# A change to a kernel

A Trainium2 kernel in raw Bass. Each change is traced through the code before it is run; then its result is given, and at the end why.

## The inputs

From the reference program:

~~~python
D_MODEL = 1024
BATCH = 1
SEQ = 512
DEPTH = 1
DEC_BATCH = 8
DEC_SEQ = 8
PAST_LEN = 256
PAGE_SIZE = 128
N_HEADS = 8
N_KV = 2
GROUP = N_HEADS // N_KV
HEAD_DIM = 64
ATTN_W = N_HEADS * HEAD_DIM
KV_W = N_KV * HEAD_DIM
CMP_LEN = 32
CMP_STRIDE = 16
SEL_LEN = 64
N_SEL = 8
WINDOW = 512
Q_BLOCK = 128
FORCE_BONUS = 1000.0
CONV_CH = D_MODEL // 2
CONV_WIDTH = 31
D_FF = 2816
FFN_CONV_WIDTH = 3
IN_W = ATTN_W + 6 * KV_W + 3 * N_HEADS + 2 * CONV_CH + 2 * D_MODEL
EPS = 1e-6
NEG = -1e30
TINY = 1e-30
kernel_name = "nsa_conformer_gated_hybrid_step"
~~~

The reference program's inputs, by name, type and shape:

~~~text
x_prompt: float32 [1, 512, 1024]
x_sample: float32 [8, 8, 1024]
cache_kv: float32 [1, 20, 128, 4, 2, 64]
state_kv_win: float32 [1, 8, 256, 2, 2, 64]
state_conv: float32 [1, 8, 30, 512]
state_ffn: float32 [1, 8, 2, 5632]
page_table: int32 [8, 2]
norm_mix_pre: float32 [1, 1024]
norm_mix_post: float32 [1, 1024]
norm_ffn_pre: float32 [1, 1024]
norm_ffn_post: float32 [1, 1024]
w_in: float32 [1, 1024, 4376]
w_phi_k: float32 [1, 2048, 64]
b_phi_k: float32 [1, 64]
w_phi_v: float32 [1, 2048, 64]
b_phi_v: float32 [1, 64]
w_attn_out: float32 [1, 512, 1024]
conv_w: float32 [1, 31, 512]
conv_b: float32 [1, 512]
conv_ln_g: float32 [1, 512]
conv_ln_b: float32 [1, 512]
w_conv_out: float32 [1, 512, 1024]
w_out: float32 [1, 1024, 1024]
w_up: float32 [1, 1024, 5632]
ffn_conv_w: float32 [1, 3, 5632]
ffn_conv_b: float32 [1, 5632]
w_down: float32 [1, 2816, 1024]
~~~

## The kernel

This version passes the check below. Parts that the changes do not touch are left out, as marked.

~~~python
from contextlib import ExitStack
import concourse.bass as bass
from concourse import mybir
F32 = mybir.dt.float32
F32R = mybir.dt.float32r
BF16 = mybir.dt.bfloat16
I32 = mybir.dt.int32
ALU = mybir.AluOpType
ACT = mybir.ActivationFunctionType
AX = mybir.AxisListType
P = 128
D = 1024
KT = D // P
SEQ = 512
DB, DT = 8, 8
NS = DB * DT
NT = SEQ + NS
TT = 5
HALF = NT // 2
PAST = 256
PAGE = 128
NPG = DB * PAST // PAGE
HEADS, KVH, G, HD = 8, 2, 4, 64
# ... lines 24 to 26 left out
CC_T = SEQ + DB * PAST
NCALL = (CC_T - CL) // CS + 1
CH = 512
CT = CH // P
CW = 31
HIST = CW - 1
SB_S = HIST + DT
EXT = HIST + SEQ + DB * SB_S
FF = 2816
FT = FF // P
# ... lines 37 to 47 left out
ROWS = [P] * 4 + [NS]
# ... lines 49 to 60 left out
S_GATE = S_Q + 4
S_G1 = S_GATE + 1
S_MRG = S_G1 + KT
S_OUT = S_MRG + 2 * KT
S_UP = S_OUT + KT
# ... lines 66 to 74 left out
AHEAD = 1
def slot_dmas(s):
    if S_Q <= s < S_GATE:
        return 2
    if S_MRG <= s < S_OUT:
        return MRG_DMAS[(s - S_MRG) % 2]
    if s == S_OUT + 1:
        return MRG_DMAS[1]
    return 1
def raw_value(s):
    return 16 * sum(slot_dmas(x) for x in range(s % 2, s + 1, 2))
UNITS = [(i, r, g, c) for i in (3, 2, 1, 0) for r in range(G) for c in (1, 2) for g in range(KVH)]
UNITS += [(4 + hf, 0, g, c) for hf in range(2) for c in (0, 1, 2) for g in range(KVH)]
NU = len(UNITS)
NPAIR = NU // 2
# ... lines 90 to 95 stand in the diff
    q, _, _, c = UNITS[n]
    return (q + 1) * P if q < 4 else (DB * NCS if c == 0 else PAST + NS)
def build_layer(nc, x_prompt, x_sample, cache_kv, state_kv_win, state_conv, state_ffn, page_table,
                g_mix_pre, g_mix_post, g_ffn_pre, g_ffn_post, w_in, w_phi_k, b_phi_k, w_phi_v, b_phi_v,
# ... lines 100 to 104 left out
    with ctx:
        base = (nc.sbuf_base + 63) // 32 * 32
        def at(name, shape, dt, col):
            return nc.alloc_sbuf_tensor_at(name, shape, dt, offset=base + 4 * col)
        A = 0
        B = A + 2 * KT * NT
        C = B + 6 * 1024
        DD = C + 4 * NT
        E = DD + 6 * NT
        FV = E + TT * 768
        GK = FV + NPG * P
        H = GK + 2 * DB * PAST
        I = H + NPG * P
        J = I + 4096 + 2 * CC_T + 2 * 768
        K = J + CT * EXT + CT * NT + 8
        zh = at("zh", [P, KT, NT], F32R, A)
        zl = at("zl", [P, KT, NT], F32R, A + KT * NT)
        sq_x = at("sq_x", [P, TT, D], F32, A)
        raw = at("raw", [P, 2, 1024], F32, B)
        wh = at("wh", [P, 2, 1024], F32R, B + 2048)
        wl = at("wl", [P, 2, 1024], F32R, B + 4096)
# ... lines 126 to 148 left out
        pcT = at("pcT", [NCP, 2, HEADS, P], F32, I + 7680)
        sc = at("sc", [P, HEADS, NCP], F32, I + 9728)
        se = at("se", [P, HEADS, NCP], F32, I + 9728 + 256)
        sm = at("sm", [P, HEADS, NCP], F32, I + 9728 + 512)
        ext = at("ext", [P, CT, EXT], F32, J)
        yc = at("yc", [P, CT, NT], F32, J + CT * EXT + 8)
        lnsq = at("lnsq", [P, CT, NT], F32, J)
        lnv = at("lnv", [P, NT], F32, J + CT * NT)
        ch = at("ch", [P, CT, NT], F32R, FV)
# ... lines 158 to 173 stand in the diff
        u = at("u", [P, 2, UEXT], F32, C + 2 * FT * NT)
        U2 = C + 2 * FT * NT + (2 * UEXT + 7) // 8 * 8
        cv = at("cv", [P, 2, CEXT], F32, U2)
        hs = at("hs", [P, NT], F32, U2 + 2 * CEXT)
        ulast = at("ulast", [P, 2 * FT, 18], F32, U2 + 2 * CEXT + NT)
        assert U2 + 2 * CEXT + NT + 2 * FT * 18 <= K - TT * D
        fb = at("fb", [P, TT, D], F32, A)
        ustage = at("ustage", [18, 2 * FF], F32, A + 2 * KT * NT - 2 * FF)
        junk2 = at("junk2", [P, 4, D], F32, A + TT * D)
# ... lines 183 to 185 left out
        def small(name, shape, dt=F32):
            cols = 1
            for d in shape[1:]:
                cols *= d
            if dt == BF16:
                cols = (cols + 1) // 2
# ... lines 192 to 226 left out
        sfT = small("sfT", [P, 2 * FT, 2 * DB])
# ... lines 228 to 230 left out
        pf = ps[:, :, :].rearrange("p b n -> p (b n)")
        LO = 512 - HALF
        def pair(q, a=0, b=NT, m=P):
            return pf[0:m, 1024 * q + LO + a:1024 * q + LO + b]
# ... lines 235 to 237 left out
        hi_done = sem("hi_done")
        lo_done = sem("lo_done")
        slot_used = sem("slot_used")
# ... lines 241 to 276 left out
        gtok_ok = sem("gtok_ok")
        g1_ok = sem("g1_ok")
        ktok_t = sem("ktok_t")
        ktok_ok = sem("ktok_ok")
# ... lines 281 to 283 left out
        kv_out = sem("kv_out")
# ... lines 285 to 322 left out
        c_step = sem("c_step")
        m_attn = sem("m_attn")
        m_sig = sem("m_sig")
# ... lines 326 to 328 left out
        m_ok = sem("m_ok")
        x1_in = sem("x1_in")
        sf_in = sem("sf_in")
        gp_in = sem("gp_in")
        gf_in = sem("gf_in")
        o_ev = sem("o_ev")
        sf_t = sem("sf_t")
        sf_ok = sem("sf_ok")
        o_tile = sem("o_tile")
# ... lines 338 to 346 left out
        z2_hi = sem("z2_hi")
        z2_ok = sem("z2_ok")
# ... lines 349 to 375 left out
        xs_v = x_sample.rearrange("b t d -> (b t) d")
# ... lines 377 to 383 left out
        rawk = raw[:, :, :].rearrange("p s (k n) -> p s k n", n=P)
        whk = wh[:, :, :].rearrange("p s (k n) -> p s k n", n=P)
        wlk = wl[:, :, :].rearrange("p s (k n) -> p s k n", n=P)
# ... lines 387 to 408 stand in the diff
                return w, ext[:, c, l:l + SEQ], yc[:, c, 0:SEQ]
            return (w, ext[:, c, HIST + SEQ:EXT].rearrange("p (b t) -> p b t", t=SB_S)[:, :, l:l + DT],
                    yc[:, c, SEQ:NT].rearrange("p (b t) -> p b t", t=DT))
        block = ctx.enter_context(nc.Block())
        @block.sync
        def _(sp):
            for i in range(4):
                sp.dma_start(x[:, i, :], x_prompt[0, i * P:(i + 1) * P, :]).then_inc(x_in[i], 16)
            sp.dma_start(x[0:NS, 4, :], xs_v).then_inc(x_in[4], 16)
            def ring_free(s):
                sp.wait_ge(hi_done, s - 1)
                sp.wait_ge(lo_done, s - 1)
            def col_tile(s, v, c0, n=P):
# ... lines 422 to 424 left out
                sp.dma_start(dst, v[:, :, c0:c0 + n]).then_inc(raw_in[s % 2], 16)
# ... lines 426 to 430 left out
            for r in range(G):
                s = S_Q + r
                ring_free(s)
                for g in range(KVH):
                    c0 = (g * G + r) * HD
# ... lines 436 to 440 left out
            with sp.Fori(0, KT // 2) as i:
                for j in range(4):
# ... lines 443 to 445 left out
                    sp.wait_ge(lo_done, split)
# ... lines 447 to 463 left out
            with sp.Fori(0, FT) as i:
                for j in range(2):
# ... lines 466 to 468 left out
                    sp.wait_ge(lo_done, split)
# ... lines 470 to 476 left out
            for i in range(TT):
                sp.wait_ge(y_ok, i + 1)
                dst = y_prompt[0, i * P:(i + 1) * P, :] if i < 4 else ys_v
                sp.dma_start(dst, x1[0:ROWS[i], i, :]).then_inc(y_out, 16)
            sp.wait_ge(y_out, 16 * TT)
        @block.gpsimd
        def _(pool):
# ... lines 484 to 558 left out
            for l in range(1, CW):
# ... lines 560 to 564 left out
            for n, (q, r, g, c) in enumerate(UNITS):
                pool.wait_ge(rinv_ok, n + 1)
                gate = gtok[:, q, c * HEADS + g * G + r:c * HEADS + g * G + r + 1] if q < 4 \
# ... lines 568 to 588 stand in the diff
                pool.wait_ge(act_ok, i + 1)
                nc.gpsimd.tensor_tensor(hs[:, 0:SEQ], cv[:, 0, 0:SEQ], cv[:, 1, 0:SEQ], ALU.mult)\
                    .then_inc(h_mul, 1)
# ... lines 592 to 596 left out
            pool.wait_ge(h_ok, FT + AHEAD)
            pool.dma_start(gpost2[:, :], g_ffn_post[0].partition_broadcast(P)).then_inc(gp2_in, 16)
# ... lines 599 to 602 left out
            pool.wait_ge(kv_out, 16 * (4 * 2 + 1 + DB))
            pool.wait_ge(cst_out, 16 * (1 + DB))
            pool.wait_ge(ffn_out, 32)
        @block.scalar
        def _(act):
            for counted in (m_sig, u_ev[0], u_ev[1]):
                act.sem_inc(counted, AHEAD)
# ... lines 610 to 618 left out
            def hi(s):
                act.wait_ge(raw_in[s % 2], raw_value(s))
                if s >= 2:
                    act.wait_ge(slot_used, s - 1)
                n = KT * 24 if s == S_GATE else 1024
                nc.scalar.copy(wh[:, s % 2, 0:n], raw[:, s % 2, 0:n]).then_inc(hi_done, 1)
# ... lines 625 to 655 left out
            def state_rows_out():
                act.wait_ge(vcopy, 2 * NPG)
                act.wait_ge(cst_t, 1)
                nc.scalar.copy(cst[96:96 + HIST, 2, :], ps[0:HIST, 5, :]).then_inc(cst_ok, 1)
                for q, (_, nb) in enumerate(SEQ_GROUPS):
                    act.wait_ge(cst_t, q + 2)
                    nc.scalar.copy(cst[0:nb * SB_S, q, :], ps[0:nb * SB_S, (6, 7, 4)[q], :]).then_inc(cst_ok, 1)
# ... lines 663 to 675 left out
            def conv_products(l0, l1):
                for l in range(l0, l1):
# ... lines 678 to 683 left out
                    for part in range(2):
                        w, src, dst = tap(CT - 1, l, part)
# ... lines 686 to 736 left out
            nc.scalar.copy(gtok[:, 0:4, :], ps[:, 5, 0:96].rearrange("p (i c) -> p i c", c=24)).then_inc(gtok_ok, 1)
            nc.scalar.copy(gtok[0:NS, 4, :], ps[0:NS, 5, 96:120]).then_inc(gtok_ok, 1)
            act.wait_ge(cst_out, 16 * (1 + DB))
            cmp_exp(0)
            act.wait_ge(conv_3, CW - 1)
            for n in range(NU + 7):
# ... lines 743 to 749 left out
                if 0 <= m < NU and m % 2:
                    q, _, _, c = UNITS[m]
# ... lines 752 to 754 left out
                    if q < 4:
                        nc.scalar.copy(pT_at[m % 4][:, 0:width(m)], ps[:, 4 + m % 2, 0:width(m)]).then_inc(pt_odd, 1)
# ... lines 757 to 759 left out
                    else:
                        nc.scalar.copy(pT_at[m % 4][:, 0:PAST], ps[:, 4 + m % 2, 0:PAST]).then_inc(pt_half, 1)
                        nc.scalar.copy(pT_at[m % 4][0:NS, PAST:PAST + P], ps[0:NS, 4 + m % 2, PAST:PAST + P])\
                            .then_inc(pt_odd, 1)
                if n == 2:
                    act.wait_ge(vc_t, 1)
                    nc.scalar.copy(vcp[:, :], ps[0:NCP, 6, 256:256 + P]).then_inc(vc_ok, 1)
                    nc.scalar.copy(vcs[:, :], ps[0:DB * NCS, 6, 384:384 + P]).then_inc(vc_ok, 1)
                if n == 4:
                    hi(S_MRG + 1)
                if n == 5:
                    act.wait_ge(ktok_ok, TT)
                    act.dma_start(kvs_v, ktok[0:NS, TT - 1, 0:512]).then_inc(kv_out, 16)
                if 6 <= n < 6 + DB:
                    b = n - 6
                    act.dma_start(wins_v[b, PAST:PAST + DT, :], ktok[b * DT:(b + 1) * DT, TT - 1, 512:768])\
                        .then_inc(kv_out, 16)
# ... lines 777 to 779 left out
                for h in range(2):
                    c = n - LN_SQ[h]
                    if 0 <= c < CT:
                        act.wait_ge(ln_xc, CT * h + c + 1)
                        cols = slice(h * HALF, (h + 1) * HALF)
                        nc.scalar.activation(lnsq[:, c, cols], yc[:, c, cols], ACT.Square).then_inc(ln_sq, 1)
# ... lines 786 to 794 left out
                for q in (3, 2, 1, 0, 4, 5):
                    if n == LAST[q] + 6:
                        act.wait_ge(pv_done, LAST[q] + 1)
                        if q < 4:
                            nc.scalar.copy(oh[:, :, q * P:(q + 1) * P],
                                           ps[:, 6, :].rearrange("p (r t) -> p r t", r=G)).then_inc(oh_ok, 1)
                        else:
                            t0 = SEQ + (q - 4) * (NS // 2)
# ... lines 803 to 808 stand in the diff
                    act.wait_ge(raw_in[b], 16 * mrg_step(b) * i + mrg_raw(j + 2))
                    act.wait_ge(slot_used, 4 * i + (S_MRG + j + 1))
                    nc.scalar.copy(wh[:, b, :], raw[:, b, :]).then_inc(hi_done, 1)
                    if j % 2 == 0:
                        act.wait_ge(m_sum, 2 * i + j // 2 + AHEAD)
                        act.wait_ge(c_step, 2 * CT)
                        nc.scalar.activation(ms[:, j // 2, 0, :], pair(j // 2), ACT.Sigmoid).then_inc(m_sig, 1)
            for st in range(2, 8):
# ... lines 817 to 823 stand in the diff
                else:
                    act.wait_ge(slot_used, s_end)
                m = ROWS[i]
                nc.scalar.activation(junk_i[0:m], ps[0:m, (half * TT + i) % 8, :], ACT.Square,
                                     accum_out=ssh[0:m, half, i:i + 1]).then_inc(done, 1)
            def square_out(i):
                act.wait_ge(o_tile, i + 1)
                m = ROWS[i]
                nc.scalar.activation(hb[0:m, i, :], out_ps(i), ACT.Square, accum_out=ss[0:m, i:i + 1]).then_inc(o_sq, 1)
            def root_out(i):
                act.wait_ge(rs2_step, 2 * i + 2)
                m = ROWS[i]
                nc.scalar.activation(rstd[0:m, i:i + 1], ss[0:m, i:i + 1], ACT.Sqrt).then_inc(rs2, 1)
            def square_x1(i):
                act.wait_ge(x1_ok, i + 1)
                m = ROWS[i]
                nc.scalar.activation(hb[0:m, i, :], x1[0:m, i, :], ACT.Square,
                                     accum_out=ss[0:m, i:i + 1]).then_inc(sq3, 1)
            def root_x1(i):
# ... lines 843 to 853 stand in the diff
                if 1 <= t < 4:
                    root_out(t - 1)
                if 2 <= t < 5:
                    square_x1(t - 2)
                if t >= 3:
                    root_x1(t - 3)
            square_out(3)
# ... lines 861 to 877 stand in the diff
                    b = (S_UP + j) % 2
                    act.wait_ge(raw_in[b], 16 * i + raw_value(S_UP + j + 2))
                    act.wait_ge(slot_used, 2 * i + (S_UP + j + 1))
                    nc.scalar.copy(wh[:, b, :], raw[:, b, :]).then_inc(hi_done, 1)
                    act.wait_ge(cv_step, 6 * i + AHEAD)
                    nc.scalar.copy(u[:, j, 2:2 + SEQ], pair(j, 0, SEQ)).then_inc(u_ev[j], 1)
                    nc.scalar.copy(u[:, j, 2 + SEQ:UEXT].rearrange("p (b t) -> p b t", t=DT + 2)[:, :, 2:DT + 2],
                                   pair(j, SEQ, NT).rearrange("p (b t) -> p b t", t=DT)).then_inc(u_ev[j], 1)
                act.wait_ge(cv_step, 6 * i + 3 + AHEAD)
                nc.scalar.activation(cv[:, 0, :], cv[:, 0, :], ACT.Gelu_apprx_tanh).then_inc(act_ok, 1)
            for kc in range(FT // 2):
                hi(S_DOWN + kc + 2)
                for q in range(2 * kc, min(2 * kc + 2, 11)):
                    act.wait_ge(ul_t, q + 1)
                    nc.scalar.copy(ustage[:, q * 512:(q + 1) * 512], ps[0:18, 5 + q % 3, :]).then_inc(ul_ev, 1)
# ... lines 893 to 910 left out
        def _(dve):
            def lo(s):
                dve.wait_ge(hi_done, s + 1)
                n = KT * 24 if s == S_GATE else 1024
                nc.vector.tensor_tensor(wl[:, s % 2, 0:n], raw[:, s % 2, 0:n], wh[:, s % 2, 0:n].bitcast(F32),
                                        ALU.subtract).then_inc(lo_done, 1)
            for counted in (m_mul, m_ok, cv_step, h_ok):
                dve.sem_inc(counted, AHEAD)
# ... lines 919 to 936 left out
            for k in range(KT):
                dve.wait_ge(zhi_ok, k + 1)
                nc.vector.scalar_tensor_tensor(zl[:, k, :], pf[:, 1024 * (k % 4):1024 * (k % 4) + NT],
                                               par[:, P_GPRE + k:P_GPRE + k + 1], zh[:, k, :].bitcast(F32),
                                               ALU.mult, ALU.subtract).then_inc(z_ok, 1)
# ... lines 942 to 959 left out
            def conv_taps(done, tiles, l0, l1):
                for l in range(l0, l1):
                    for part in range(2):
                        for n, c in enumerate(tiles):
                            w, src, dst = tap(c, l, part)
                            if l == 0:
                                if part == 0 and n == 0:
                                    dve.wait_ge(hist_ok, 2 * CT)
                                    dve.wait_ge(ext0, 1)
                                    dve.wait_ge(glu_p, tiles[-1] + 1)
                                    dve.wait_ge(glu_ok, tiles[-1] + 1)
                                nc.vector.tensor_scalar(dst, src, w, par[:, P_CB + c:P_CB + c + 1], ALU.mult,
                                                        ALU.add).then_inc(done, 1)
                            else:
                                dve.wait_ge(done, (2 * (l - 1) + part) * len(tiles) + n + 1)
                                nc.vector.scalar_tensor_tensor(dst, src, w, dst, ALU.mult, ALU.add)\
                                    .then_inc(done, 1)
# ... lines 977 to 981 left out
            def cmp_soft(i):
# ... lines 983 to 987 left out
                nc.vector.tensor_tensor(sc[:, :, :], sc[:, :, :],
                                        cmax[:, :].unsqueeze(2).broadcast_to([P, HEADS, NCP]),
                                        ALU.subtract).then_inc(ce_in, 1)
            def cmp_norm(i):
                dve.wait_ge(ce_ok, i + 1)
                if i >= 1:
                    dve.wait_ge(pct_full, 2 * i)
                link(nc.vector.tensor_tensor(se[:, :, :], se[:, :, :],
                                             c01[:, 3 - i, :].unsqueeze(1).broadcast_to([P, HEADS, NCP]), ALU.mult))
                link(nc.vector.tensor_reduce(csum[:, :], se[:, :, :], AX.X, ALU.add))
                link(nc.vector.tensor_scalar(csum[:, :], csum[:, :], TINY, None, ALU.max))
                link(nc.vector.reciprocal(csum[:, :], csum[:, :]))
                link(nc.vector.tensor_tensor(cgate[:, :], csum[:, :], gtok[:, 3 - i, 0:HEADS], ALU.mult))
                nc.vector.tensor_tensor(sm[:, :, :], se[:, :, :],
                                        cgate[:, :].unsqueeze(2).broadcast_to([P, HEADS, NCP]),
                                        ALU.mult).then_inc(pc_ok, 1)
# ... lines 1004 to 1009 left out
            for s in range(S_MRG):
# ... lines 1011 to 1013 left out
                if s < S_KV:
                    past(2 * s)
                    past(2 * s + 1)
                    if s % 2:
                        c = s // 2
                        dve.wait_ge(sg_ok, c + 1)
                        dve.wait_ge(slot_used, s + 1)
                        nc.vector.tensor_tensor(ext[:, c, HIST:HIST + SEQ], sg[:, 0:SEQ], pair(e % 2, 0, SEQ),
                                                ALU.mult).then_inc(glu_p, 1)
                        nc.vector.tensor_tensor(
                            ext[:, c, HIST + SEQ:EXT].rearrange("p (b t) -> p b t", t=SB_S)[:, :, HIST:SB_S],
                            sg[:, SEQ:NT].rearrange("p (b t) -> p b t", t=DT),
                            pair(e % 2, SEQ, NT).rearrange("p (b t) -> p b t", t=DT), ALU.mult)\
                            .then_inc(glu_ok, 1)
# ... lines 1028 to 1039 stand in the diff
                    nc.vector.tensor_reduce(nmax[:, n:n + 1], ps[:, n % 4, 0:width(n)], AX.X, ALU.max, negate=True)\
                        .then_inc(nmax_ok, 1)
                if 1 <= n <= NU:
# ... lines 1043 to 1045 left out
                if 0 <= m < NU and m % 2 == 0:
                    q, _, _, c = UNITS[m]
# ... lines 1048 to 1053 left out
                    elif c == 0:
                        nc.vector.tensor_copy(pT_at[m % 4][0:DB * NCS, 0:P], ps[0:DB * NCS, 4 + m % 2, 0:P])\
                            .then_inc(pt_ok, 1)
                    else:
# ... lines 1058 to 1063 stand in the diff
                    if n == FIRST[3 - i] - 7:
# ... lines 1065 to 1073 stand in the diff
                    nc.vector.tensor_copy(rsel[:, :], ps[:, 5, 256:256 + G]).then_inc(rsel_ok, 1)
                    dve.wait_ge(rsel_ok, 1)
                    for hf in range(2):
# ... lines 1077 to 1083 left out
                for h in range(2):
                    cols = slice(h * HALF, (h + 1) * HALF)
# ... lines 1086 to 1095 left out
                if 0 <= c < CT:
                    dve.wait_ge(ln_step, 2)
                    cols = slice(c * NT // CT, (c + 1) * NT // CT)
                    nc.vector.reciprocal(lnv[:, cols], lnv[:, cols]).then_inc(ln_step, 1)
# ... lines 1100 to 1105 left out
                for q in (3, 2, 1, 0, 4, 5):
                    if n == LAST[q] + 6:
                        dve.wait_ge(oh_ok, place(q) + 1)
                        if q < 4:
                            nc.vector.tensor_tensor(
                                ol[:, :, q * P:(q + 1) * P], ps[:, 6, :].rearrange("p (r t) -> p r t", r=G),
                                oh[:, :, q * P:(q + 1) * P].bitcast(F32), ALU.subtract).then_inc(ol_ok, 1)
                        else:
                            t0 = SEQ + (q - 4) * (NS // 2)
                            nc.vector.tensor_tensor(
# ... lines 1116 to 1118 left out
                                ALU.subtract).then_inc(ol_ok, 1)
            for c in range(CT):
                dve.wait_ge(silu_ok, c + 1)
                nc.vector.tensor_copy(ch[:, c, :], lnsq[:, c, :]).then_inc(c_step, 1)
                dve.wait_ge(c_step, 2 * c + 1)
                nc.vector.tensor_tensor(cl[:, c, :], lnsq[:, c, :], ch[:, c, :].bitcast(F32), ALU.subtract)\
                    .then_inc(c_step, 1)
            dve.wait_ge(kv_out, 16 * (4 * 2 + 1 + DB))
            with dve.Fori(0, KT // 2) as i:
                for j in range(4):
                    b = (S_MRG + j) % 2
                    dve.wait_ge(hi_done, 4 * i + (S_MRG + j + 3))
                    nc.vector.tensor_tensor(wl[:, b, :], raw[:, b, :], wh[:, b, :].bitcast(F32), ALU.subtract)\
                        .then_inc(lo_done, 1)
                    if j % 2 == 1:
                        h = j // 2
                        m = 2 * i + h
                        dve.wait_ge(m_sig, 2 * i + h + 1 + AHEAD)
                        dve.wait_ge(m_attn, 2 * i + h + 1)
                        nc.vector.tensor_tensor(ms[:, h, 0, :], ms[:, h, 0, :], pair(2), ALU.mult).then_inc(m_mul, 1)
                        dve.wait_ge(slot_used, 4 * i + (S_MRG + j + 1))
                        nc.vector.tensor_tensor(ms[:, h, 1:2, :], g1[:, bass.ds(m, 1), :], pair(3).unsqueeze(1),
                                                ALU.mult).then_inc(m_mul, 1)
                        dve.wait_ge(m_sum, 2 * i + h + 1 + AHEAD)
                        nc.vector.tensor_scalar(mh[:, bass.ds(m, 1), :], msum[:, h:h + 1, :], 1.0, None, ALU.mult)\
                            .then_inc(m_hi, 1)
                        dve.wait_ge(m_hi, 2 * i + h + 1)
                        nc.vector.tensor_tensor(ml[:, bass.ds(m, 1), :], msum[:, h:h + 1, :],
                                                mh[:, bass.ds(m, 1), :].bitcast(F32), ALU.subtract).then_inc(m_ok, 1)
# ... lines 1148 to 1156 stand in the diff
                cols = slice(half * 512, (half + 1) * 512)
                nc.vector.tensor_tensor(out[0:m, i, cols], ps[0:m, (half * TT + i) % 8, :], gain[0:m, cols],
                                        ALU.mult).then_inc(done, 1)
            def first_half(sq, pre):
                dve.wait_ge(sq, TT)
                nc.vector.tensor_scalar(ssh[:, 0, 0:4], ssh[:, 0, 0:4], 1.0 / D, EPS, ALU.mult, ALU.add)\
                    .then_inc(pre, 1)
                nc.vector.tensor_scalar(ssh[0:NS, 0, 4:5], ssh[0:NS, 0, 4:5], 1.0 / D, EPS, ALU.mult, ALU.add)\
# ... lines 1165 to 1179 left out
            def scaled_out(i):
# ... lines 1181 to 1186 left out
                nc.vector.tensor_tensor(hb[0:m, i, :], out_ps(i), gpost[0:m, :], ALU.mult).then_inc(o_ev, 1)
            def add_out(i):
                dve.wait_ge(rs2, i + 1)
                dve.wait_ge(o_ev, i + 1)
# ... lines 1191 to 1193 left out
            def mean_x1(i):
                dve.wait_ge(sq3, i + 1)
                m = ROWS[i]
                nc.vector.tensor_scalar(ss[0:m, i:i + 1], ss[0:m, i:i + 1], 1.0 / D, EPS, ALU.mult, ALU.add)\
                    .then_inc(rs3_step, 1)
                dve.wait_ge(rs3_step, 2 * i + 1)
                nc.vector.reciprocal(ss[0:m, i:i + 1], ss[0:m, i:i + 1]).then_inc(rs3_step, 1)
            def norm_x1(i):
                dve.wait_ge(rs3, i + 1)
# ... lines 1203 to 1213 stand in the diff
            for t in range(6):
                if t < 3:
                    scaled_out(t)
                if 1 <= t < 4:
                    add_out(t - 1)
                if 2 <= t < 5:
                    mean_x1(t - 2)
# ... lines 1221 to 1243 stand in the diff
                for j in range(2):
                    b = (S_UP + j) % 2
                    dve.wait_ge(hi_done, 2 * i + (S_UP + j + 3))
                    nc.vector.tensor_tensor(wl[:, b, :], raw[:, b, :], wh[:, b, :].bitcast(F32), ALU.subtract)\
                        .then_inc(lo_done, 1)
                    t = i + FT * j
                    hist = u[:, j, 2 + SEQ:UEXT].rearrange("p (b t) -> p b t", t=DT + 2)
                    dve.wait_ge(cv_step, 6 * i + 3 * j + AHEAD)
# ... lines 1252 to 1254 left out
                    dve.wait_ge(u_ev[j], 2 * i + 2 + AHEAD)
# ... lines 1256 to 1260 left out
                    if j == 0:
                        dve.wait_ge(h_mul, 2 * i + AHEAD)
# ... lines 1263 to 1265 left out
                    for l in (1, 2):
                        dve.wait_ge(cv_step, 6 * i + 3 * j + l + AHEAD)
# ... lines 1268 to 1270 left out
                dve.wait_ge(h_mul, 2 * i + 2 + AHEAD)
# ... lines 1272 to 1274 left out
                nc.vector.tensor_tensor(hl[:, bass.ds(i, 1), :], hs[:, :].unsqueeze(1),
                                        hh[:, bass.ds(i, 1), :].bitcast(F32), ALU.subtract).then_inc(h_ok, 1)
# ... lines 1277 to 1292 left out
        def _(pe):
            def three(out, a, b, start, stop):
                (ah, al), (bh, bl) = a, b
                nc.tensor.matmul(out, ah, bh, start=start, stop=False)
                nc.tensor.matmul(out, ah, bl, start=False, stop=False)
                return nc.tensor.matmul(out, al, bh, start=False, stop=stop)
            def tile(q, slot, k0, kn, src, m=P, view=None, halves=(0, 1)):
# ... lines 1300 to 1311 stand in the diff
            nc.tensor.transpose(ps[:, 6, 0:P], par_raw[:, 0, :], ident[:, :])
            nc.tensor.transpose(ps[:, 6, P:2 * P], par_raw[:, 1, :], ident[:, :])
            m = P_ALL - 2 * P
            nc.tensor.transpose(ps[:, 6, 2 * P:P_ALL], par_raw[0:m, 2, :], ident[0:m, 0:m]).then_inc(par_t, 1)
            def turn_x(src, full, taken):
                for k in range(KT):
# ... lines 1318 to 1321 left out
                    for i in range(TT):
                        c0 = 1024 * (k % 4) + i * P
# ... lines 1324 to 1359 left out
            def state_rows():
# ... lines 1361 to 1363 left out
                for q, (b0, nb) in enumerate(SEQ_GROUPS):
                    if q == 2:
                        pe.wait_ge(cmp_ok, 2)
                    for c in range(CT):
                        c0 = HIST + SEQ + b0 * SB_S
# ... lines 1369 to 1371 left out
            def kv_rows(i):
# ... lines 1373 to 1379 left out
                for j in range(6):
                    c0 = (6 if i < 4 else 4) * 512 + j * P
# ... lines 1382 to 1446 left out
            def scores(p):
                q, r, _, c = UNITS[2 * p]
# ... lines 1449 to 1483 left out
            def turn(p):
# ... lines 1485 to 1488 left out
                for n in (2 * p, 2 * p + 1):
                    w = width(n)
                    c0 = 0
# ... lines 1492 to 1497 left out
            def values(p):
                q, r, _, c = UNITS[2 * p]
# ... lines 1500 to 1505 left out
                if q < 4:
                    cols = slice(r * P, (r + 1) * P)
# ... lines 1508 to 1541 left out
            for n in range(NU + 6):
                p = n // 2
                if n == 2:
                    pe.wait_ge(cmp_ok, 4)
                    nc.tensor.transpose(ps[0:NCP, 6, 256:256 + P], vcmpT[:, 0:NCP], ident[:, :])
                    nc.tensor.transpose(ps[0:DB * NCS, 6, 384:384 + P], vcmpT[:, NCP:], ident[:, :]).then_inc(vc_t, 1)
# ... lines 1548 to 1558 left out
                if n == 1:
                    pe.wait_ge(const_ok, 2)
                    pe.wait_ge(gtok_ok, 2)
                    nc.tensor.transpose(ps[:, 5, 256:256 + G], rselT[:, :], ident[0:G, 0:G])
                    for hf in range(2):
                        mm = nc.tensor.matmul(ps[:, 5, 128 + 32 * hf:128 + 32 * hf + 24], rowsel[0:NS, hf, :],
                                              gtok[0:NS, 4, :], start=True, stop=True)
                    mm.then_inc(gsel_mm, 1)
# ... lines 1567 to 1575 stand in the diff
                    if n == LN_MEAN[h]:
                        if h == 0:
                            pe.wait_ge(pct_ok, 8)
                            pe.wait_ge(conv_01, 4 * CW)
                            pe.wait_ge(conv_2, 2 * CW)
                            pe.wait_ge(conv_3, CW - 1)
# ... lines 1582 to 1601 left out
            with pe.Fori(0, KT // 2) as i:
                for j in range(4):
                    b = (S_MRG + j) % 2
                    h = j // 2
                    pe.wait_ge(lo_done, 4 * i + (S_MRG + j + 1))
                    if j % 2 == 0:
                        pe.wait_ge(m_sig, 2 * i + h + AHEAD)
                        tile(h, b, 0, KT, z).then_inc(slot_used, 1)
                    else:
                        pe.wait_ge(m_mul, 4 * i + 2 * h + AHEAD)
                        pe.wait_ge(ol_ok, 6)
                        tile(2, b, 0, CT, (oh, ol)).then_inc(m_attn, 1)
                        pe.wait_ge(c_step, 2 * CT)
                        tile(3, b, CT, CT, (ch, cl)).then_inc(slot_used, 1)
            def token_major(s0, kn, lhs, lhs_ok, bank4, taken, tile_done, after):
                for half in range(2):
                    for kc in range(kn // 2):
                        s = s0 + half * (kn // 2) + kc
                        pe.wait_ge(lo_done, s + 1)
                        pe.wait_ge(lhs_ok, 2 * kc + 2 + AHEAD)
                        for i in range(TT):
# ... lines 1623 to 1627 left out
                            for kk in range(2):
                                k = 2 * kc + kk
                                mm = three(ps[0:ROWS[i], bk % 8, :],
                                           (lhs[0][:, k, i * P:i * P + ROWS[i]], lhs[1][:, k, i * P:i * P + ROWS[i]]),
                                           (whc[:, s % 2, kk, :], wlc[:, s % 2, kk, :]), k == 0, k == kn - 1)
                            if half == 1 and kc == kn // 2 - 1 and i < TT - 1:
                                mm.then_inc(tile_done, 1)
                        mm.then_inc(slot_used, 1)
# ... lines 1636 to 1642 stand in the diff
                               (mh[:, k, i * P:i * P + ROWS[i]], ml[:, k, i * P:i * P + ROWS[i]]),
                               (w[0][:, kk, :], w[1][:, kk, :]), k == 0, k == KT - 1)
                    if used:
                        mm.then_inc(slot_used, 1)
                return mm
            def turn_z2(i):
                pe.wait_ge(xn2, i + 1)
                for k in range(KT):
                    mm = nc.tensor.transpose(z2_ps(i)[:, k, :], hb[0:ROWS[i], i, k * P:(k + 1) * P],
                                             ident[0:ROWS[i], 0:ROWS[i]])
                mm.then_inc(z2_full, 1)
            for kc in range(KT // 2):
                pe.wait_ge(m_ok, 2 * kc + 2 + AHEAD)
                for half in range(2):
                    pe.wait_ge(lo_done, S_OUT + 2 * kc + half + 1)
                    for i in range(3):
                        if kc == 0 and i == 2:
                            pe.wait_ge(m_mul, 2 * KT + AHEAD)
                        mm = out_mm(i, kc, half)
                        if kc == KT // 2 - 1 and half == 1:
                            mm.then_inc(o_tile, 1)
            for kc in range(KT // 2):
                for half in range(2):
# ... lines 1666 to 1704 stand in the diff
                pe.wait_ge(u_kept, 4 * FT)
                for q in range(2 * kc, min(2 * kc + 2, 11)):
                    if q >= 3:
# ... lines 1708 to 1712 left out
            pe.wait_ge(u_ev[0], 2 * FT + AHEAD)
            pe.wait_ge(u_ev[1], 2 * FT + AHEAD)
# ... lines 1715 to 1738 left out
~~~

## The check

Each version is built for the chip and then run in the instruction-level simulator with its race detector on. The run must end, and the outputs must be finite and agree with the reference within bounds. A version can fail by a data race, a semaphore race, a deadlock, NaN or inf, wrong values, a read of memory that it has not written, or a refusal by the build. The simulator fills memory that was never written with NaN and refuses most reads of bytes that still belong to an earlier tile.

## Change 1, to the kernel above

~~~diff
--- before.py
+++ after.py
@@ -90,6 +90,9 @@
 LAST = [max(n for n, u in enumerate(UNITS) if u[0] == q) for q in range(6)]
 LN_ROOT, LN_NORM, LN_SWISH = NU, NU, NU + 4
 FIRST = [min(n for n, u in enumerate(UNITS) if u[0] == q) for q in range(6)]
+def taps_by(s, s0):
+    done = sum(3 if t < S_G1 else 2 for t in range(s0, s))
+    return CW * done // (3 * (S_G1 - s0) + 2 * KT)
 def place(q):
     return 3 - q if q < 4 else q
 def width(n):
@@ -158,16 +161,18 @@
         cl = at("cl", [P, CT, NT], F32R, FV + CT * NT)
         mh = at("mh", [P, KT, NT], F32R, I + KT * NT)
         ml = at("ml", [P, KT, NT], F32R, I)
-        ms = at("ms", [P, 2, 2, NT], F32, J)
-        msum = at("msum", [P, 2, NT], F32, J + 4 * NT)
+        ms = at("ms", [P, 2, 2, NT], F32, E)
+        msum = at("msum", [P, 2, NT], F32, E + 4 * NT)
         hb = at("hb", [P, TT, D], F32, FV)
         sf = at("sf", [2 * DB, 2 * FF], F32, C)
-        gpost = at("gpost", [P, D], F32, C + 2 * FF)
-        woh = at("woh", [P, 6, 1024], F32R, A)
-        wol = at("wol", [P, 3, 1024], F32R, A + 6 * 1024)
-        wol2 = at("wol2", [P, 3, 1024], F32R, FV + TT * D)
+        z2 = at("z2", [P, 2, 2, KT, HALF], F32R, A)
+        wo1 = at("wo1", [P, 2, 2, 1024], F32R, A)
+        wo2 = at("wo2", [P, 2, 2, 1024], F32R, A + 2 * KT * HALF)
+        wo3 = at("wo3", [P, 3, 1024], F32R, FV + TT * D)
+        wo4 = at("wo4", [P, 1024], F32R, E)
+        gpost = at("gpost", [P, D], F32, J - 1536)
         gffn = at("gffn", [P, D], F32, J - 512)
-        assert FV + TT * D + 3 * 1024 <= I and J - 512 + D <= K - TT * D
+        assert FV + TT * D + 3 * 1024 <= I and J - 512 + D <= K - TT * D and C + 2 * FF <= E
         x1 = at("x1", [P, TT, D], F32, K - TT * D)
         hh = at("hh", [P, FT, NT], F32R, C)
         hl = at("hl", [P, FT, NT], F32R, C + FT * NT)
@@ -387,22 +392,29 @@
         rawc = raw[:, :, :].rearrange("p s (k n) -> p s k n", n=512)
         whc = wh[:, :, :].rearrange("p s (k n) -> p s k n", n=512)
         wlc = wl[:, :, :].rearrange("p s (k n) -> p s k n", n=512)
-        def out_w(st):
-            if st < 2:
-                b = (S_OUT + st) % 2
-                return whc[:, b], wlc[:, b]
-            low = wol[:, st - 2] if st < 5 else wol2[:, st - 5]
-            return woh[:, st - 2].rearrange("p (k n) -> p k n", n=512), low.rearrange("p (k n) -> p k n", n=512)
-        def out_ps(i):
-            q = 1024 * (i % 4)
-            return pf[0:ROWS[i], q:q + D]
-        def z2_ps(i):
-            q = 1024 * (1 + i % 3)
-            return pf[:, q:q + KT * ROWS[i]].rearrange("p (k t) -> p k t", t=ROWS[i])
         def mrg_step(b):
             return sum(MRG_DMAS[j % 2] for j in range(4) if (S_MRG + j) % 2 == b)
         def mrg_raw(j):
             return raw_value(S_MRG + j)
+        def out_w(st):
+            if st < 2:
+                b = (S_OUT + st) % 2
+                return wh[:, b, :], wl[:, b, :]
+            if st < 4:
+                return wo1[:, st - 2, 0, :], wo1[:, st - 2, 1, :]
+            if st < 6:
+                return wo2[:, st - 4, 0, :], wo2[:, st - 4, 1, :]
+            return wo3[:, st - 6, :], wo3[:, 2, :] if st == 6 else wo4[:, :]
+        def out_ps(i):
+            q = 1024 * (i if i < 4 else 2)
+            return pf[0:ROWS[i], q:q + D]
+        def z2_ps(i):
+            q = 1024 * (0, 1, 3, 1, 3)[i]
+            return pf[:, q:q + KT * ROWS[i]].rearrange("p (k t) -> p k t", t=ROWS[i])
+        def z2_piece(n):
+            i, a, b, h, c0 = ((0, 0, P, 0, 0), (1, 0, P, 0, P), (2, 0, 32, 0, 2 * P), (2, 32, P, 1, 0),
+                              (3, 0, P, 1, 96), (4, 0, NS, 1, 96 + P))[n]
+            return i, z2_ps(i)[:, :, a:b], z2[:, h, 0, :, c0:c0 + b - a], z2[:, h, 1, :, c0:c0 + b - a]
         def tap(c, l, part):
             w = par[:, P_CW + l * CT + c:P_CW + l * CT + c + 1]
             if part == 0:
@@ -568,21 +580,22 @@
                     else gsel[:, q - 4, c * KVH + g:c * KVH + g + 1]
                 w = probs_at[n % 4][:, 0:width(n)]
                 nc.gpsimd.tensor_scalar(w, w, rinv[:, n:n + 1], gate, ALU.mult, ALU.mult).then_inc(scaled, 1)
+            pool.wait_ge(c_step, 2 * CT)
+            pool.wait_ge(m_attn, 1)
+            for i in range(TT):
+                src = x_prompt[0, i * P:(i + 1) * P, :] if i < 4 else xs_v
+                pool.dma_start(x1[0:ROWS[i], i, :], src).then_inc(x1_in, 16)
+            pool.dma_start(gffn[:, :], g_ffn_pre[0].partition_broadcast(P)).then_inc(gf_in, 16)
+            pool.dma_start(gpost[:, :], g_mix_post[0].partition_broadcast(P)).then_inc(gp_in, 16)
             with pool.Fori(0, KT // 2) as i:
                 for j in range(2):
                     pool.wait_ge(m_ok, 2 * i + j + AHEAD)
                     pool.wait_ge(m_mul, 4 * i + 2 * j + 2 + AHEAD)
                     nc.gpsimd.tensor_tensor(msum[:, j, :], ms[:, j, 0, :], ms[:, j, 1, :], ALU.add)\
                         .then_inc(m_sum, 1)
-            pool.wait_ge(m_ok, KT + AHEAD)
-            for i in range(TT):
-                src = x_prompt[0, i * P:(i + 1) * P, :] if i < 4 else xs_v
-                pool.dma_start(x1[0:ROWS[i], i, :], src).then_inc(x1_in, 16)
             pool.wait_ge(slot_used, S_OUT)
             pool.wait_ge(kv_out, 16 * (4 * 2 + 1 + DB))
             pool.dma_start(sf[:, :], state_ffn[0].rearrange("b t f -> (b t) f")).then_inc(sf_in, 16)
-            pool.dma_start(gpost[:, :], g_mix_post[0].partition_broadcast(P)).then_inc(gp_in, 16)
-            pool.dma_start(gffn[:, :], g_ffn_pre[0].partition_broadcast(P)).then_inc(gf_in, 16)
             with pool.Fori(0, FT) as i:
                 pool.wait_ge(h_ok, i + AHEAD)
                 pool.wait_ge(cv_step, 6 * i + 6 + AHEAD)
@@ -803,6 +816,7 @@
                             nc.scalar.copy(oh[:, :, t0:t0 + NS // 2].rearrange("p r (b t) -> p b r t", t=DT),
                                            ps[:, 6, 0:P].rearrange("p (b r t) -> p b r t", r=G, t=DT))\
                                 .then_inc(oh_ok, 1)
+            act.wait_ge(kv_out, 16 * (4 * 2 + 1 + DB))
             with act.Fori(0, KT // 2) as i:
                 for j in range(4):
                     b = (S_MRG + j) % 2
@@ -817,7 +831,7 @@
                 s = S_OUT + st
                 act.wait_ge(raw_in[s % 2], raw_value(s))
                 act.wait_ge(slot_used, S_OUT - 1)
-                nc.scalar.copy(woh[:, st - 2, :], raw[:, s % 2, :]).then_inc(hi_done, 1)
+                nc.scalar.copy(out_w(st)[0], raw[:, s % 2, :]).then_inc(hi_done, 1)
             def square(i, half, s_end, junk_i, done):
                 if half == 1 and i < TT - 1:
                     act.wait_ge(o_tile if s_end == S_UP else d_tile, i + 1)
@@ -843,11 +857,16 @@
                 act.wait_ge(rs3_step, 2 * i + 2)
                 m = ROWS[i]
                 nc.scalar.activation(rstd[0:m, i:i + 1], ss[0:m, i:i + 1], ACT.Sqrt).then_inc(rs3, 1)
-            def z2_high(i):
+            def z2_high(n):
+                i, src, high, _ = z2_piece(n)
                 act.wait_ge(z2_full, i + 1)
-                act.wait_ge(o_tile, TT)
-                m = ROWS[i]
-                nc.scalar.copy(zh[:, :, i * P:i * P + m], z2_ps(i)).then_inc(z2_hi, 1)
+                if n < 3:
+                    act.wait_ge(slot_used, S_OUT + 4)
+                else:
+                    act.wait_ge(o_tile, TT)
+                if n == 3:
+                    act.wait_ge(z2_ok, 3)
+                nc.scalar.copy(high, src).then_inc(z2_hi, 1)
             for t in range(6):
                 if t < 3:
                     square_out(t)
@@ -861,17 +880,17 @@
             root_out(3)
             square_x1(3)
             root_x1(3)
+            for n in range(3):
+                z2_high(n)
             hi(S_UP)
             hi(S_UP + 1)
-            z2_high(0)
             square_out(4)
-            z2_high(1)
+            z2_high(3)
             root_out(4)
-            z2_high(2)
+            z2_high(4)
             square_x1(4)
-            z2_high(3)
             root_x1(4)
-            z2_high(4)
+            z2_high(5)
             act.wait_ge(u_pad, 1)
             with act.Fori(0, FT) as i:
                 for j in range(2):
@@ -1028,12 +1047,10 @@
                 for done, tiles in ((conv_01, (0, 1)), (conv_2, (2,))):
                     s0 = S_GLU + 2 * (tiles[-1] + 1)
                     if s0 <= s < S_MRG:
-                        conv_taps(done, tiles, CW * (s - s0) // (S_MRG - s0), CW * (s + 1 - s0) // (S_MRG - s0))
+                        conv_taps(done, tiles, taps_by(s, s0), taps_by(s + 1, s0))
                 if s == S_GATE:
                     dve.wait_ge(cst_out, 16 * (1 + DB))
                     cmp_soft(0)
-            dve.wait_ge(gtok_ok, 2)
-            cmp_norm(0)
             for n in range(NU + 7):
                 if n < NU:
                     dve.wait_ge(s_full, n + 1)
@@ -1058,6 +1075,9 @@
                         nc.vector.tensor_copy(pT_at[m % 4][:, 0:PAST], ps[:, 4 + m % 2, 0:PAST]).then_inc(pt_part, 1)
                         nc.vector.tensor_copy(pT_at[m % 4][0:NS, PAST:PAST + P], ps[0:NS, 4 + m % 2, PAST:PAST + P])\
                             .then_inc(pt_ok, 1)
+                if n == 1:
+                    dve.wait_ge(gtok_ok, 2)
+                    cmp_norm(0)
                 if n == 4:
                     lo(S_MRG + 1)
                 for i in range(4):
@@ -1065,9 +1085,9 @@
                         cmp_soft(i)
                     if n == FIRST[3 - i] - 5:
                         cmp_norm(i)
-                    if n == (FIRST[3 - i] - 2 if i else 0):
+                    if n == (FIRST[3 - i] - 2 if i else 4):
                         cmp_turn(i, 0)
-                    if n == (FIRST[3 - i] if i else 1):
+                    if n == (FIRST[3 - i] if i else 6):
                         cmp_turn(i, 1)
                 if n == 1:
                     dve.wait_ge(gsel_mm, 1)
@@ -1148,9 +1168,8 @@
             for st in range(2, 8):
                 s = S_OUT + st
                 dve.wait_ge(hi_done, s + 1)
-                low = wol[:, st - 2, :] if st < 5 else wol2[:, st - 5, :]
-                nc.vector.tensor_tensor(low, raw[:, s % 2, :], woh[:, st - 2, :].bitcast(F32), ALU.subtract)\
-                    .then_inc(lo_done, 1)
+                high, low = out_w(st)
+                nc.vector.tensor_tensor(low, raw[:, s % 2, :], high.bitcast(F32), ALU.subtract).then_inc(lo_done, 1)
             def gained(i, half, sq, out, gain, done):
                 dve.wait_ge(sq, half * TT + i + 1)
                 m = ROWS[i]
@@ -1203,11 +1222,10 @@
                 m = ROWS[i]
                 nc.vector.scalar_tensor_tensor(hb[0:m, i, :], x1[0:m, i, :], rstd[0:m, i:i + 1], gffn[0:m, :],
                                                ALU.mult, ALU.mult).then_inc(xn2, 1)
-            def z2_low(i):
-                dve.wait_ge(z2_hi, i + 1)
-                m = ROWS[i]
-                nc.vector.tensor_tensor(zl[:, :, i * P:i * P + m], z2_ps(i), zh[:, :, i * P:i * P + m].bitcast(F32),
-                                        ALU.subtract).then_inc(z2_ok, 1)
+            def z2_low(n):
+                _, src, high, low = z2_piece(n)
+                dve.wait_ge(z2_hi, n + 1)
+                nc.vector.tensor_tensor(low, src, high.bitcast(F32), ALU.subtract).then_inc(z2_ok, 1)
             dve.wait_ge(gp_in, 16)
             dve.wait_ge(gf_in, 16)
             dve.wait_ge(x1_in, 16 * TT)
@@ -1221,23 +1239,23 @@
                 if t >= 3:
                     norm_x1(t - 3)
             scaled_out(3)
+            dve.wait_ge(sf_t, 1)
+            nc.vector.tensor_copy(sfT[:, :, :].rearrange("p t r -> p (t r)"), pf[:, 1024:1024 + 2 * FT * 16])\
+                .then_inc(sf_ok, 1)
             add_out(3)
             mean_x1(3)
             norm_x1(3)
-            dve.wait_ge(sf_t, 1)
-            nc.vector.tensor_copy(sfT[:, :, :].rearrange("p t r -> p (t r)"), pf[:, 2048:2048 + 2 * FT * 16])\
-                .then_inc(sf_ok, 1)
+            for n in range(3):
+                z2_low(n)
             lo(S_UP)
             lo(S_UP + 1)
-            z2_low(0)
             scaled_out(4)
-            z2_low(1)
+            z2_low(3)
             add_out(4)
-            z2_low(2)
+            z2_low(4)
             mean_x1(4)
-            z2_low(3)
             norm_x1(4)
-            z2_low(4)
+            z2_low(5)
             dve.wait_ge(sf_ok, 1)
             nc.vector.memset(u[:, :, 0:2], 0.0).then_inc(u_pad, 1)
             with dve.Fori(0, FT) as i:
@@ -1300,12 +1318,15 @@
                 for h in halves:
                     cols = slice(h * HALF, (h + 1) * HALF)
                     for k in range(kn):
+                        if src is z2:
+                            a = (src[:, h, 0, k, :], src[:, h, 1, k, :])
+                        else:
+                            a = (src[0][:, k, cols], src[1][:, k, cols])
                         if view is None:
                             w = (whk[:, slot, k0 + k, :], wlk[:, slot, k0 + k, :])
                         else:
                             w = (view[0][:, k, :], view[1][:, k, :])
-                        last = three(pair(q, h * HALF, (h + 1) * HALF, m), w,
-                                     (src[0][:, k, cols], src[1][:, k, cols]), k == 0, k == kn - 1)
+                        last = three(pair(q, h * HALF, (h + 1) * HALF, m), w, a, k == 0, k == kn - 1)
                 return last
             pe.wait_ge(const_ok, 1)
             pe.wait_ge(par_in, 16 * 9)
@@ -1567,9 +1588,9 @@
                 for i in range(4):
                     if n == FIRST[3 - i] - 8:
                         cmp_scores(i)
-                    if n == (FIRST[3 - i] - 3 if i else 0):
+                    if n == (FIRST[3 - i] - 3 if i else 3):
                         cmp_turn(i, 0)
-                    if n == (FIRST[3 - i] - 1 if i else 1):
+                    if n == (FIRST[3 - i] - 1 if i else 5):
                         cmp_turn(i, 1)
                 for h in range(2):
                     cols = slice(h * HALF, (h + 1) * HALF)
@@ -1636,7 +1657,7 @@
                         after(half, kc)
             pe.wait_ge(m_sig, KT + AHEAD)
             def out_mm(i, kc, half, used=False):
-                w = out_w(2 * kc + half)
+                w = [v.rearrange("p (k n) -> p k n", n=512) for v in out_w(2 * kc + half)]
                 for kk in range(2):
                     k = 2 * kc + kk
                     mm = three(out_ps(i)[:, half * 512:(half + 1) * 512],
@@ -1666,39 +1687,40 @@
                     mm = out_mm(3, kc, half)
             mm.then_inc(o_tile, 1)
             pe.wait_ge(sf_in, 16)
-            pe.wait_ge(o_ev, 3)
+            pe.wait_ge(o_ev, 2)
             for t in range(2 * FT):
-                mm = nc.tensor.transpose(pf[:, 2048 + 16 * t:2048 + 16 * (t + 1)], sf[:, t * P:(t + 1) * P],
+                mm = nc.tensor.transpose(pf[:, 1024 + 16 * t:1024 + 16 * (t + 1)], sf[:, t * P:(t + 1) * P],
                                          ident[0:16, 0:16])
             mm.then_inc(sf_t, 1)
             turn_z2(0)
+            pe.wait_ge(o_ev, 3)
             for kc in range(KT // 2):
                 for half in range(2):
                     mm = out_mm(4, kc, half, kc in (1, 2))
-                if kc == 1:
+                if kc == 0:
                     pe.wait_ge(sf_ok, 1)
                     turn_z2(1)
+                if kc == 1:
+                    pe.wait_ge(o_ev, 4)
+                    turn_z2(2)
             mm.then_inc(o_tile, 1)
-            pe.wait_ge(o_ev, 4)
-            turn_z2(2)
-            pe.wait_ge(z2_ok, 1)
+            pe.wait_ge(z2_ok, 2)
             turn_z2(3)
             pe.wait_ge(lo_done, S_UP + 1)
             pe.wait_ge(z2_ok, 3)
-            pe.wait_ge(o_ev, TT)
-            tile(0, S_UP % 2, 0, KT, z, halves=(0,))
-            pe.wait_ge(z2_ok, 4)
+            tile(0, S_UP % 2, 0, KT, z2, halves=(0,))
+            pe.wait_ge(lo_done, S_UP + 2)
+            pe.wait_ge(z2_ok, 5)
+            tile(1, (S_UP + 1) % 2, 0, KT, z2, halves=(0,))
             turn_z2(4)
-            pe.wait_ge(lo_done, S_UP + 2)
-            tile(1, (S_UP + 1) % 2, 0, KT, z, halves=(0,))
-            pe.wait_ge(z2_ok, TT)
-            tile(0, S_UP % 2, 0, KT, z, halves=(1,)).then_inc(slot_used, 1)
-            tile(1, (S_UP + 1) % 2, 0, KT, z, halves=(1,)).then_inc(slot_used, 1)
+            pe.wait_ge(z2_ok, 6)
+            tile(0, S_UP % 2, 0, KT, z2, halves=(1,)).then_inc(slot_used, 1)
+            tile(1, (S_UP + 1) % 2, 0, KT, z2, halves=(1,)).then_inc(slot_used, 1)
             with pe.Fori(1, FT) as i:
                 for j in range(2):
                     pe.wait_ge(lo_done, 2 * i + (S_UP + j + 1))
                     pe.wait_ge(u_ev[j], 2 * i + AHEAD)
-                    tile(j, (S_UP + j) % 2, 0, KT, z).then_inc(slot_used, 1)
+                    tile(j, (S_UP + j) % 2, 0, KT, z2).then_inc(slot_used, 1)
             def last_rows(half, kc):
                 if half or kc > 5:
                     return
~~~

### Trace

1. The diff in order.
   - `taps_by` re-spreads the DVE conv taps.
   - `ms`, `msum` move from J to E.
   - `z2`, `wo1`..`wo4` replace `woh`, `wol`, `wol2`; `gpost` moves to J-1536.
   - `out_w`, `out_ps`, `z2_ps`, `z2_piece` change views and PSUM pairs.
   - Pool loads `x1`, `gffn`, `gpost` before the merge loop.
   - ACT gains a `kv_out` wait; `z2_high`/`z2_low` work in six pieces.
   - `cmp_norm(0)` moves into the attention loop, and `cmp_turn(0, ·)` moves later in it.
   - `tile` accepts `z2`; the PE order around sf, tile 4 and the first up tiles changes.

2. Columns: NT=576, so B=9216, C=15360, DD=17664, E=21120, FV=24960, GK=27008, H=31104, I=33152, J=43904, K=49600. `x1` is 44480..49600, `gffn` 43392..44416, `gpost` 42368..43392. `mh` ends at I+9216=42368, exactly where `gpost` begins. `sf` ends at 20992, below E. `ms` is 21120..23424 and `msum` ends at 24576, below FV. `hb` ends at 30080, where `wo3` starts; `wo3` ends at I. No total grows.

3. Taps: the denominator is `3 * (S_G1 - s0) + 2 * KT`, and S_MRG=S_G1+2·... needs checking: `S_MRG = S_G1 + KT`, so at s=S_MRG `done` equals the denominator and the result is CW=31. At s=s0 it is 0. Consecutive slots share endpoints, so each tap runs once, in order; the waits on `done` inside `conv_taps` are unchanged.

4. Can `ms` at E hit live key/value rows? E is the block of TT*768 columns that fits `ktok`, read by output DMAs and, probably, by PE `values`. ACT writes `ms` after `act.wait_ge(kv_out, 16 * (4 * 2 + 1 + DB))` and after `pv_done` for every q in its loop. DVE has the same `kv_out` wait, and Pool's `msum` follows `m_mul`. DVE already needed that `kv_out` total at this point, so the new ACT wait adds no cycle that the printed lines show. Ordered.

5. Early Pool loads. `x1` covers `lnsq`, `yc` and `lnv`; `c_step` 2*CT=8 means that DVE's last read of `lnsq` is finished. `gpost` and `gffn` cover `pcT` (40832..42880), `sc`, `se` and `sm`. `m_attn` 1 comes from PE after `ol_ok` 6, hence after all attention. Could Pool's wait deadlock, since `m_sum` comes from Pool? The first `m_attn` needs `m_mul` ≥ 0+0+1, met by DVE's AHEAD increment, and `tile(h)` needs `m_sig` ≥ 1, met by ACT's. Neither needs a Pool sum. No cycle.

6. Staged weights. ACT writes `wo1` (0..4096) and `wo2` (4608..8704) over `zh`/`zl` after `slot_used` S_OUT-1. The one merge slot left reads `oh`, `ol`, `ch`, `cl`, not z. `wo3` is filled from st=6 on; its raw data needs the ring's earlier `lo_done`, which DVE gives only after the merge loop, where its last `slot_used` wait is for S_OUT. `wo4` lies on `ms`; DVE writes it after `m_sum` reached its total. The conditional in `out_w` binds only the second tuple element, so st=6 gives (wo3[0], wo3[2]) and st=7 gives (wo3[1], wo4).

7. When may `z2` overwrite the weights? Half 0 (0..4608) lies on `wo1`, used at kc=1. In `out_mm`, `if used` stands inside the `kk` loop, so each used call adds 2: after kc=1 of tile 4 the count is S_OUT+4, after kc=2 it is S_OUT+8. `z2_high` n<3 waits for S_OUT+4, and tile 4 is the last reader of `wo1`. Half 1 (4608..9216) waits `o_tile` TT. Both close. `hi(S_UP)` needs S_OUT+7, also reached.

8. Piece shapes: 128+128+32=288 fills half 0; 96+128+64=288 fills half 1. Tile 2 splits at 32. Every element of `z2` is written before the half that reads it: `z2_ok` 3 for half 0, 6 for half 1.

9. PSUM pairs. Tile outputs 0..3 take pairs 0..3; tile 4 takes pair 2 after `o_ev` 3. The sf transposes take pair 1 (1024..1728) after `o_ev` 2. `turn_z2(0)` takes pair 0 after `xn2` 1, which follows tile 0's evacuation. `turn_z2(1)` reuses pair 1 after `sf_ok`. `turn_z2(2)` takes pair 3 after `o_ev` 4. `turn_z2(3)` reuses pair 1 after `z2_ok` 2, `turn_z2(4)` pair 3 after `z2_ok` 5, past pieces 2 and 3. Up tile 0 writes pair 0 after `z2_ok` 3; up tile 1 writes pair 1 after `z2_ok` 5, the release of tile 3's rows.

10. Can ACT and DVE read one bank together? The Trainium skill's PSUM page counts even two reads of one bank by different engines as a collision. `z2_low(n)` follows `z2_hi` n+1, so only ACT's piece n+1 may overlap it. Pieces 2 and 3 share pair 3, and `if n == 3: act.wait_ge(z2_ok, 3)` separates them. The other neighbours sit in pairs 0/1, 1/3, 3/1 and 1/3. Closed.

11. Cycle test of the tail. DVE: scaled_out(3), `sf_t`, copy, norm(3), low 0-2, lo, lo, scaled_out(4), low 3, add_out(4), low 4, mean, norm(4), low 5. PE before `sf_t` needs `o_ev` 2 and `sf_in`; then `xn2` 1, `o_ev` 3, `sf_ok` 1, `xn2` 2, `o_ev` 4 from scaled_out(3) and `xn2` 3; the three `xn2` counts are already issued in DVE's loop. ACT reaches high 0-2, hi, hi, square 4, high 3, root 4, high 4, square_x1, root_x1, high 5. `turn_z2(3)` needs `z2_ok` 2 and `xn2` 4; `turn_z2(4)` needs `xn2` 5, after low 4, which needs only `z2_full` 4. No cycle.

12. `cmp_norm(0)` runs at DVE n=1, PE turns at 3 and 5, DVE copies at 4 and 6. `ce_ok` 1 and `gtok_ok` come from ACT before its loop. The next `cmp_scores` is at n=8. PE's loop ends at n=NU+5 for the last pair, so `values(0)` most likely falls at n=6 or 7, after PE's turn at 5. The exact line and the bank of `cmp_turn` are left out, so the printed lines do not decide this further.

13. `gpost` now shares columns with `cv` and `hs`; DVE's last `gpost` read, scaled_out(4), precedes the up loop through `o_ev`, `xn2` 5 and `z2_ok` 6. Operands stay F32R for matmuls, with `.bitcast(F32)` on DVE reads.

14. No fault was found. The riskiest new access is `z2` half 0 over `wo1` while tile 4 still multiplies; `act.wait_ge(slot_used, S_OUT + 4)` closes it, given two increments per used call. The remaining doubt is the left-out `values`/`cmp_turn` placement. A pass is expected.

Verdict before the run: it passes the check (chance of passing: 84 in 100).

### Result

The version passed the check. It also gave the right result on a Trainium2 chip.

## Why change 1 passed

A near version failed with a data race:

~~~text
RaceCondition: Single-core race (core 0)
WRITE(ms_89) without proper synchronization with prior op READ(ktok_58) that updates kv_out to 16, but this WRITE only waited on kv_out >= 0. The prior op is SDMA packets on HWDGE queue of Activation (qActDynamicHW) engines 0,1,2,3,4,5,6,7,8,9,10,11,12,13,14,15 (#20 on engine 0).
Prior Instruction I-1343 : ACT DMACopy wait:S[ktok_ok]>=1 out=[dt.float32@out_2_dram_set:[[512, 128], [1, 512]]] in=[dt.float32@ktok_58_set:[[3840, 128], [1, 512]]] queue=qActDynamicHW mode=Copy oob_is_err=True cce_op=AluOpType.bypass single_packet=False ant_dge_precooked=True  update:S[kv_out]+=16
[cut]
~~~

From that version to this one:

~~~diff
--- before.py
+++ after.py
@@ -817,4 +817,5 @@
                                            ps[:, 6, 0:P].rearrange("p (b r t) -> p b r t", r=G, t=DT))\
                                 .then_inc(oh_ok, 1)
+            act.wait_ge(kv_out, 16 * (4 * 2 + 1 + DB))
             with act.Fori(0, KT // 2) as i:
                 for j in range(4):
@@ -864,4 +865,6 @@
                 else:
                     act.wait_ge(o_tile, TT)
+                if n == 3:
+                    act.wait_ge(z2_ok, 3)
                 nc.scalar.copy(high, src).then_inc(z2_hi, 1)
             for t in range(6):
~~~

The easiest place to break is the move of `ms` from J to E. `ktok` also lies there: the message's partition step of 3840 equals TT*768, the size of the block from E to FV. Its rows go to DRAM by DMAs that count on `kv_out`. ACT makes the first write to `ms`, the Sigmoid in the merge loop. Without the added line, nothing on ACT makes that write wait for the DMAs to finish reading.

`act.wait_ge(kv_out, 16 * (4 * 2 + 1 + DB))` closes this by waiting for 16 × 17 = 272, the whole count. The near version lacked it, and its message names `WRITE(ms_89)` against `READ(ktok_58)`, with `kv_out >= 0` as all that the write had waited for. The cut message does not name the writer. It is likely ACT's Sigmoid, since DVE keeps its own `kv_out` wait. In the kernel before the change `ms` lay at J, off `ktok`.

The rule comes from the message and agrees with the Trainium skill's DMA page: only a DMA's full completion count shows that it has finished, and issue order on a queue does not show it. The other added wait, `act.wait_ge(z2_ok, 3)`, is not what this message reports; no run of a version lacking only that one is shown.

The trace in hindsight. Step 4 decided it: it asked whether `ms` at E meets rows still being sent out and closed on the ACT `kv_out` wait, the line the near version lacked.

Step 10 is false in "only ACT's piece n+1 may overlap it". Pieces 0 to 2 have no `z2_ok` wait, so ACT's piece 2 may overlap DVE's piece 0; they sit in pairs 3 and 0, so nothing collides.

Step 12 guessed at the left-out `values` and `cmp_turn` lines. The pass settles that for the simulator, and the chip run gave right values.

To carry over. When a buffer is moved onto a region that output DMAs still read, check that the first engine to write it there waits for the full completion count of those DMAs. A wait held by another engine does not cover it unless a semaphore raised after that wait orders the write, and issue order on the same queue does not cover a compute write such as ACT's Sigmoid here.
